# A change to a kernel

A Trainium2 kernel in raw Bass. Each change is traced through the code before it is run; then its result is given, and at the end why.

## The inputs

From the reference program:

~~~python
D_MODEL = 1024
BATCH = 1
SEQ = 512
DEPTH = 1
DEC_BATCH = 1
DEC_SEQ = 1024
PAST_LEN = 128
D_RWKV = 512
RWKV_HEAD = 64
RWKV_HEADS = D_RWKV // RWKV_HEAD
W_LORA = 32
A_LORA = 32
G_LORA = 96
GN_EPS = 64e-5
C_CONV = 512
CONV_W = 31
LN_EPS = 1e-5
N_BRANCHES = 2
N_EXPERTS = 16
D_FF_EXPERT = 1024
CAPACITY_FACTOR = 2
RMS_EPS = 1e-6
RWKV_COLS = 3 * D_RWKV + 2 * W_LORA + 2 * A_LORA + G_LORA
IN_COLS = RWKV_COLS + 2 * C_CONV + N_BRANCHES * D_MODEL
kernel_name = "hybrid_rwkv7_conformer_ec_moe_encoder"
_drawn_inputs = setup_inputs
def setup_inputs(seed: int = 0) -> dict:
    key = jax.random.key(seed)
    ks = jax.random.split(key, 32)
    L, D, E, F = DEPTH, D_MODEL, N_EXPERTS, D_FF_EXPERT
    f32 = jnp.float32
    nrm = lambda k, shape, s: jax.random.normal(k, shape, f32) * s
    return {
        "x_prompt": nrm(ks[0], (BATCH, SEQ, D), 1.0),
        "x_sample": nrm(ks[1], (DEC_BATCH, DEC_SEQ, D), 1.0),
        "norm_mix": 1.0 + nrm(ks[2], (L, D), 0.05),
        "w_in": nrm(ks[3], (L, D, IN_COLS), D ** -0.5),
        "shift_mu_prev": jax.random.uniform(ks[4], (L, RWKV_COLS), f32, 0.0, 0.5),
        "shift_mu_next": jax.random.uniform(ks[5], (L, RWKV_COLS), f32, 0.0, 0.5),
        "decay_w0": jax.random.uniform(ks[6], (L, 2, D_RWKV), f32, -5.0, -1.0),
        "decay_up": nrm(ks[7], (L, 2, W_LORA, D_RWKV), 0.1),
        "iclr_a0": nrm(ks[8], (L, 2, D_RWKV), 0.1),
        "iclr_up": nrm(ks[9], (L, 2, A_LORA, D_RWKV), 0.1),
        "gate_up": nrm(ks[10], (L, G_LORA, D_RWKV), G_LORA ** -0.5),
        "k_k": 0.85 + nrm(ks[11], (L, D_RWKV), 0.05),
        "k_a": 1.0 + nrm(ks[12], (L, D_RWKV), 0.05),
        "r_k": nrm(ks[13], (L, RWKV_HEADS, RWKV_HEAD), 0.1),
        "lnx_w": 1.0 + nrm(ks[14], (L, D_RWKV), 0.05),
        "lnx_b": nrm(ks[15], (L, D_RWKV), 0.02),
        "w_o_rwkv": nrm(ks[16], (L, D_RWKV, D), D_RWKV ** -0.5),
        "dw_kernel": nrm(ks[17], (L, CONV_W, C_CONV), CONV_W ** -0.5),
        "dw_bias": nrm(ks[18], (L, C_CONV), 0.02),
        "conv_ln_w": 1.0 + nrm(ks[19], (L, C_CONV), 0.05),
        "conv_ln_b": nrm(ks[20], (L, C_CONV), 0.02),
        "w_o_conv": nrm(ks[21], (L, C_CONV, D), C_CONV ** -0.5),
        "w_out": nrm(ks[22], (L, D, D), D ** -0.5),
        "norm_ffn": 1.0 + nrm(ks[23], (L, D), 0.05),
        "router_w": nrm(ks[24], (L, D, E), D ** -0.5),
        "router_b": nrm(ks[25], (L, E), 0.01),
        "exp_w_gate": nrm(ks[26], (L, E, D, F), D ** -0.5),
        "exp_w_up": nrm(ks[27], (L, E, D, F), D ** -0.5),
        "exp_w_down": nrm(ks[28], (L, E, F, D), F ** -0.5),
        "norm_final": 1.0 + nrm(ks[29], (D,), 0.05),
    }
def setup_inputs(seed=0):
    import zlib
    import numpy as np
    out = dict(_drawn_inputs(seed))
    spreads = {}
    factors = {'decay_up': 4.592,
     'iclr_a0': 3.725,
     'k_k': 3.644,
     'k_a': 2.898,
     'lnx_w': 3.434,
     'lnx_b': 7.835,
     'dw_bias': 4.051,
     'conv_ln_b': 5.72,
     'router_b': 25.484,
     'conv_ln_w': 3.485,
     'norm_ffn': 2.703}
    for name, (base, spread) in spreads.items():
        noise = np.random.default_rng([zlib.crc32(name.encode()), seed]).standard_normal(out[name].shape)
        drawn = base * np.exp(spread * noise) if base else spread * noise
        out[name] = __import__('jax').numpy.asarray(drawn.astype(out[name].dtype))
    for name, factor in factors.items():
        out[name] = (out[name] * factor).astype(out[name].dtype)
    return out
~~~

## The kernel

This version passes the check below. Parts that the changes do not touch are left out, as marked.

~~~python
import numpy as np
import concourse.bass as bass
from concourse import mybir
from contextlib import ExitStack
F32 = mybir.dt.float32
U32 = mybir.dt.uint32
F32R = mybir.dt.float32r
ALU = mybir.AluOpType
ACT = mybir.ActivationFunctionType
AXIS = mybir.AxisListType
P = 128
D = 1024
KD = D // P
# ... lines 14 to 29 left out
CAP = [2 * T_PROMPT // E, 2 * T_SAMPLE // E]
# ... lines 31 to 71 left out
        after = t[:, None] > t[None, :] if d == 0 else t[:, None] < t[None, :]
# ... lines 73 to 187 left out
AHEAD, RING, LEVELS = 4, 5, 2
# ... lines 189 to 243 left out
def scan_front(nc, a, g):
# ... lines 245 to 354 left out
    def invert_first(dve, ch):
        tt = nc.vector.tensor_tensor
        dve.wait_ge(e.l_g[0], 16 * 4)
        low, x = e.GB[0], e.XB[0][:, :, 1, :]
        ch.link(tt(x, low[:], mk("eye", 0, BASE * BASE).rearrange("p (r c) -> p r c", c=BASE), ALU.add))
        for q in range(BASE - 2, 0, -1):
            right = BASE - 1 - q
            part = e.outer_v[:, 0:q, 0:right]
            ch.link(tt(part, low[:, 0:q, q:q + 1].to_broadcast([P, q, right]),
# ... lines 364 to 370 left out
def project(nc, a, g, block, e):
    with ExitStack() as ctx:
# ... lines 373 to 376 left out
        w_high = [sb(f"w_high{j}", [P, KD * P], F32R) for j in range(2)]
        w_low = [sb(f"w_low{j}", [P, KD * P], F32R) for j in range(2)]
# ... lines 379 to 409 left out
        up_in, w_in, w_high_done, w_split = sem("p_up_in"), sem("p_w_in"), sem("p_w_high_done"), sem("p_w_split")
# ... lines 411 to 462 left out
        def _(sp):
            def load(t):
                if t >= 1:
                    sp.wait_ge(w_split, t)
# ... lines 467 to 549 left out
        def _(pe):
# ... lines 551 to 564 left out
            def first(t, b, k):
                c = slice(k * P, (k + 1) * P)
                nc.tensor.matmul(bank(t, b)[:], w_high[t][:, c], h_high[:, k, tok(b)],
                                 start=(k == 0), stop=False)
                nc.tensor.matmul(bank(t, b)[:], w_high[t][:, c], h_low[:, k, tok(b)], start=False, stop=False)
                return nc.tensor.matmul(bank(t, b)[:], w_low[t][:, c], h_high[:, k, tok(b)],
# ... lines 571 to 576 left out
            def product(t, k):
                c = slice(k * P, (k + 1) * P)
                for b in range(NB):
                    nc.tensor.matmul(bank(t, b)[:], w_high[t % 2][:, c], h_high[:, k, tok(b)],
                                     start=(k == 0), stop=False)
                for b in range(NB):
                    nc.tensor.matmul(bank(t, b)[:], w_high[t % 2][:, c], h_low[:, k, tok(b)],
                                     start=False, stop=False)
                for b in range(NB):
                    mm = nc.tensor.matmul(bank(t, b)[:], w_low[t % 2][:, c], h_high[:, k, tok(b)],
# ... lines 587 to 635 left out
            for b in range(NB):
                for t in range(2):
                    if b == 0:
                        pe.wait_ge(w_split, t + 1)
# ... lines 640 to 669 left out
            for t in range(2, N_TILES):
                pe.wait_ge(w_split, t + 1)
# ... lines 672 to 685 left out
        def _(pool):
            tt = nc.gpsimd.tensor_tensor
            def low(t):
                pool.wait_ge(w_high_done, t + 1)
                tt(w_low[t % 2][:], w[:], w_high[t % 2][:].bitcast(F32), ALU.subtract).then_inc(w_split, 1)
            def h_rest(b):
                for n in (1, 2):
                    pool.wait_ge(h_high_done, 4 * b + n + 1)
                    c = slice(2 * n, 2 * n + 2)
                    tt(h_low[:, c, tok(b)], x[b][:, c, :], h_high[:, c, tok(b)].bitcast(F32), ALU.subtract)\
                        .then_inc(h_low_p, 1)
            def exclusive(p):
                pool.wait_ge(v_scan, p + 1)
                tt(f0, f2, f0, ALU.subtract).then_inc(l_excl, 1)
# ... lines 700 to 711 left out
            low(0)
            h_rest(0)
            low(1)
            h_rest(1)
            h_rest(2)
            for s in range(1, N_TILES + 1):
                if s + 1 < N_TILES:
                    low(s + 1)
# ... lines 720 to 724 left out
        def _(act):
            def load(t):
                act.wait_ge(w_split, t)
                act.dma_start(w[:], a["w_in"][ORDER[t], :, :]).then_inc(w_in, 16)
            def high(t):
# ... lines 730 to 732 left out
                nc.scalar.activation(w_high[t % 2][:], w[:], ACT.Copy).then_inc(w_high_done, 1)
# ... lines 734 to 901 left out
        def _(dve):
# ... lines 903 to 909 left out
            def low(b, n):
                dve.wait_ge(h_high_done, 4 * b + n + 1)
                c = slice(2 * n, 2 * n + 2)
                tt(h_low[:, c, tok(b)], x[b][:, c, :], h_high[:, c, tok(b)].bitcast(F32), ALU.subtract)\
                    .then_inc(h_low_v, 1)
# ... lines 915 to 922 left out
            for b in range(NB):
                dve.wait_ge(rooted, b + 1)
                scale(b, range(0, 4))
                low(b, 0)
                scale(b, range(4, KD))
                low(b, 3)
            dve.wait_ge(up_split, 1)
            for r in (seg[1], seg[3]):
                tt(up_parts[r, :, :, :, :], up[r, :, :, :, :], up_parts[r, :, :, :, :].bitcast(F32), ALU.subtract)\
# ... lines 932 to 935 left out
            def rank_rest():
                r = rank_rest_rows
                for n in range(2):
                    for d in range(2):
                        dve.wait_ge(rank_high, 2 * n + d + 1)
                        tt(rank[n][d][r, :], dup[r, n, d, :], rank[n][d][r, :].bitcast(F32), ALU.subtract)\
# ... lines 942 to 1062 left out
MIX_TILES = 2 * KD
QT = BLK // P
def scan(nc, a, g, block, e):
    with ExitStack() as ctx:
# ... lines 1067 to 1460 left out
        def _(pool):
# ... lines 1462 to 1464 left out
            def invert(m, half=None):
# ... lines 1466 to 1474 left out
                low, x, scratch = GB[s][r, :, :], XB[s][r, :, 1, :], outer[r, :, :]
                ch.link(tt(x, low, eye[r, :, :], ALU.add))
                for q in range(BASE - 2, 0, -1):
                    right = BASE - 1 - q
                    part = scratch[:, 0:q, 0:right]
                    ch.link(tt(part, low[:, 0:q, q:q + 1].to_broadcast([n, q, right]),
# ... lines 1481 to 1688 left out
def mixing(nc, a, g):
    SLOTS = MIX_TILES * NB
    SEG = 2 * E
    with ExitStack() as ctx:
# ... lines 1693 to 1695 left out
        w_high = [sb(f"x_w_high{j}", [P, D], F32R) for j in range(2)]
        w_low = [sb(f"x_w_low{j}", [P, D], F32R) for j in range(2)]
# ... lines 1698 to 1705 left out
        sq = [sb(f"x_sq{i}", [P, BLK]) for i in range(CT)]
        ya, lnw, lnb = g.ya, g.lnw, g.lnb
        yb = [sb(f"x_yb{j}", [P, DR]) for j in range(2)]
        vt = [sb(f"x_vt{j}", [P, DR]) for j in range(QT)]
        x = [sb(f"x_x{j}", [P, D]) for j in range(2)]
        h = [sb(f"x_h{j}", [P, D]) for j in range(2)]
        norm = sb("x_norm", [P, D])
        sg, gup = sb("x_sg", [GLORA, BLK]), sb("x_gup", [GLORA, DR])
        small = [sb(f"x_small{j}", [P, 4, HEADS]) for j in range(QT)]
        rw, rb = sb("x_rw", [P, KD, E]), sb("x_rb", [P, E])
        lgt = sb("x_lgt", [P, BLK])
        rw_wide, add_groups = sb("x_rw_wide", [P, KD, 2 * E]), sb("x_add_groups", [P, E])
        lg, aff = sb("x_lg", [P, QT, E]), sb("x_aff", [P, QT, E])
        rs = sb("x_rs", [P, 6, QT])
        score, score_p = sb("x_score", [48, BLK]), sb("x_score_p", [48, BLK // 2])
        top, top_p = sb("x_top", [48, CAP[1]]), sb("x_top_p", [48, CAP[0]])
        place, place_p = sb("x_place", [48, CAP[1]], U32), sb("x_place_p", [48, CAP[0]], U32)
        first, first_p = sb("x_first", [48, CAP[1]]), sb("x_first_p", [48, 2 * CAP[0]])
        pick, pick_p = sb("x_pick", [48, CAP[1]]), sb("x_pick_p", [48, CAP[0]])
        diff, diff_p = sb("x_diff", [48, CAP[1]]), sb("x_diff_p", [48, CAP[0]])
        rest, rest_p = sb("x_rest", [48, CAP[1]]), sb("x_rest_p", [48, CAP[0]])
        w_in = [sem(f"x_w_in{j}") for j in range(2)]
        g_in, x0_in = [sem(f"x_g_in{j}") for j in range(3)], [sem(f"x_x0_in{j}") for j in range(3)]
        y_in, yb_in = [sem(f"x_y_in{j}") for j in range(QT)], [sem(f"x_yb_in{j}") for j in range(2)]
        sg_in, gup_in, cv_in, c_in = (sem(f"x_{n}") for n in ("sg_in", "gup_in", "cv_in", "c_in"))
        x_stored, h_stored = [sem(f"x_x_stored{j}") for j in range(2)], [sem(f"x_h_stored{j}") for j in range(2)]
        w_high_done, w_split, tiles, halves = (sem(f"x_{n}") for n in ("w_high_done", "w_split", "tiles", "halves"))
        ab_read, mixed, m_high_done, m_split, x_done = (
            sem(f"x_{n}") for n in ("ab_read", "mixed", "m_high_done", "m_split", "x_done"))
        p_sum, p_weighed, p_shifted = sem("x_p_sum"), sem("x_p_weighed"), sem("x_p_shifted")
        centred, squared, summed, rooted, normed, extra, done, gate, turned, y_high_done, y_split = (
            sem(f"x_{n}") for n in ("centred", "squared", "summed", "rooted", "normed", "extra", "done", "gate",
                                    "turned", "y_high_done", "y_split"))
        c_mean, c_centred, c_squared, c_var, c_rooted, c_normed, c_silu, c_high_done, c_split = (
            sem(f"x_c_{n}") for n in ("mean", "centred", "squared", "var", "rooted", "normed", "silu", "high_done",
                                      "split"))
        scored, lg_copied, lg_turned, x_turned, x_squared, x_copied, x_summed, x_rooted, h_done = (
            sem(f"x_{n}") for n in ("scored", "lg_copied", "lg_turned", "x_turned", "x_squared", "x_copied",
                                    "x_summed", "x_rooted", "h_done"))
        shifted, exped, weighed, aff_t, filled, picked, picked_t, kept = (
            sem(f"x_{n}") for n in ("shifted", "exped", "weighed", "aff_t", "filled", "picked", "picked_t", "kept"))
        inverted, x_scaled = sem("x_inverted"), sem("x_x_scaled")
        x_tile_squared, x_folded, x_table = sem("x_x_tile_squared"), sem("x_x_folded"), sem("x_x_table")
        junk = sb("x_junk", [P, 1])
        rw_done, dve_step = sem("x_rw_done"), sem("x_dve_step")
        tok = lambda n: slice(MIX_ORDER[n] * BLK, (MIX_ORDER[n] + 1) * BLK)
        rows = lambda n, q: slice(MIX_ORDER[n] * BLK + q * P, MIX_ORDER[n] * BLK + (q + 1) * P)
        cols = lambda q: slice(q * P, (q + 1) * P)
        heads = lambda v: v[:].rearrange("p (h c) -> p h c", c=HD)
        each = lambda v: v.unsqueeze(2).to_broadcast([P, HEADS, HD])
        gates = g.gates.rearrange("(s k p) t -> s k p t", s=2, p=P)
        ab_bank = lambda j: (g.bank[2 * (j % 2)], g.bank[2 * (j % 2) + 1])
        out_bank = lambda o: g.bank[o % 4]
        small_bank, turn_bank = g.bank[4], g.bank[6]
        gate_bank = lambda q: g.bank[(5, 7)[q % 2]]
        x_bank = g.banks[:, 5 * BLK:7 * BLK]
        score_bank = g.bank[7]
# ... lines 1763 to 1768 stand in the diff
        squares_at = lambda j: (range(j - KD - 3, j - KD - 2) if KD + 3 <= j < MIX_TILES - 1 else
                                range(4, KD - 1) if j == MIX_TILES - 1 else ())
        with nc.Block() as block:
            @block.sync
            def _(sp):
                def load_w(s):
                    if s >= 2:
                        sp.wait_ge(w_split, s - 1)
                    sp.dma_start(w[s % 2][:], a["w_mix"][s % MIX_TILES, :, :]).then_inc(w_in[s % 2], 16)
                def load_gates(i):
                    if i >= 3:
                        sp.wait_ge(m_split, i - 2)
                    n, j = divmod(i, KD)
                    sp.dma_start(ga[i % 3][:], gates[0, j, :, tok(n)]).then_inc(g_in[i % 3], 16)
                    sp.dma_start(gb[i % 3][:], gates[1, j, :, tok(n)]).then_inc(g_in[i % 3], 16)
                def load_x0(i):
                    if i >= 3:
                        sp.wait_ge(x_done, i - 2)
                    n, o = divmod(i, KD)
                    sp.dma_start(x0[i % 3][:], a["xT"][:, o, tok(n)]).then_inc(x0_in[i % 3], 16)
                def load_y(n, q):
                    sp.wait_ge(turned, later(n, q) + 1)
                    sp.dma_start(ya[q][:], g.y_dram[0, rows(n, q), :]).then_inc(y_in[q], 16)
                    sp.dma_start(vt[q][:], g.v_tok[rows(n, q), :]).then_inc(y_in[q], 16)
                def load_yb(n, q):
                    t = later(n, q)
                    if t >= 2:
                        sp.wait_ge(p_sum, t - 1)
                    sp.dma_start(yb[q % 2][:], g.y_dram[1, rows(n, q), :]).then_inc(yb_in[q % 2], 16)
                def load_sg(n):
                    if n >= 1:
                        sp.wait_ge(gate, QT * n)
                    sp.dma_start(sg[:], g.sg_dram[:, tok(n)]).then_inc(sg_in, 16)
                def load_cv(n):
                    sp.wait_ge(c_split, CT * n)
                    sp.dma_start(cv[:], g.conv_dram[:, :, tok(n)]).then_inc(cv_in, 16)
                def store_x(n, q):
                    sp.wait_ge(x_copied, QT * n + q + 1)
                    sp.dma_start(g.xacc[rows(n, q), :], x_at(n, q)).then_inc(x_stored[q % 2], 16)
                def store_h(n, q):
                    sp.wait_ge(h_done, QT * n + q + 1)
                    sp.dma_start(g.h2[rows(n, q), :], h[q % 2][:]).then_inc(h_stored[q % 2], 16)
                load_sg(0)
                sp.dma_start(gup[:], a["gate_up"]).then_inc(gup_in, 16)
                load_w(0)
                load_w(1)
                load_gates(0)
                load_gates(1)
                for s in range(SLOTS):
                    n, j = divmod(s, MIX_TILES)
                    if s + 2 < SLOTS:
                        load_w(s + 2)
                    if j < KD and KD * n + j + 2 < NB * KD:
                        load_gates(KD * n + j + 2)
                    if KD + 1 <= j < KD + 6:
                        load_x0(KD * n + j - KD + 2)
# ... lines 1825 to 1828 left out
                        store_h(n - 1, j - 2)
                    if n + 1 < NB:
                        if j == 0:
                            load_cv(n + 1)
                        if j == 3:
                            load_sg(n + 1)
                        if 1 <= j < 1 + QT:
                            load_y(n + 1, j - 1)
                        if j in (1, 2, 4, 5):
                            load_yb(n + 1, (1, 2, 4, 5).index(j))
                for q in range(QT):
                    store_x(NB - 1, q)
                for q in range(QT):
                    store_h(NB - 1, q)
                for j in range(2):
                    sp.wait_ge(x_stored[j], 16 * QT * NB // 2)
                    sp.wait_ge(h_stored[j], 16 * QT * NB // 2)
            @block.gpsimd
            def _(pool):
                tt = nc.gpsimd.tensor_tensor
                def low(s):
                    pool.wait_ge(w_high_done, s + 1)
                    tt(w_low[s % 2][:], w[s % 2][:], w_high[s % 2][:].bitcast(F32), ALU.subtract).then_inc(w_split, 1)
                def both(n, q):
                    t = later(n, q)
                    pool.wait_ge(y_in[q], 32 * n)
                    pool.wait_ge(yb_in[q % 2], 16 * (t // 2 + 1))
                    tt(ya[q][:], ya[q][:], yb[q % 2][:], ALU.add).then_inc(p_sum, 1)
                def weigh(n, q):
                    t = later(n, q)
                    pool.wait_ge(normed, t + 1)
                    tt(ya[q][:], ya[q][:], lnw[:], ALU.mult).then_inc(p_weighed, 1)
                def shift_extra(n, q):
                    pool.wait_ge(extra, later(n, q) + 1)
                    tt(vt[q][:], vt[q][:], lnb[:], ALU.add).then_inc(p_shifted, 1)
                def conv_low(n, i):
                    pool.wait_ge(c_high_done, CT * n + i + 1)
                    tt(c_low[:, i, :], cv[:, i, :], c_high[:, i, :].bitcast(F32), ALU.subtract).then_inc(c_split, 1)
                def x_norm(n, q):
                    t = QT * n + q
                    pool.wait_ge(x_copied, t + 1)
                    pool.wait_ge(inverted, QT * n + 1)
                    pool.wait_ge(h_stored[q % 2], 16 * (t // 2))
                    tt(h[q % 2][:], x_at(n, q), rs[:, 2, q:q + 1].to_broadcast([P, D]), ALU.mult).then_inc(x_scaled, 1)
                    pool.wait_ge(x_scaled, q + 1)
                    tt(h[q % 2][:], h[q % 2][:], norm[:], ALU.mult).then_inc(h_done, 1)
                def fold_square(o):
                    pool.wait_ge(x_tile_squared, o + 1)
                    if o >= 2:
                        pool.wait_ge(x_folded, o - 1)
                    tt(sq[3][:], sq[3][:], square_at(o)[:], ALU.add).then_inc(x_folded, 1)
                pool.dma_start(rw[:], a["router_w"]).then_inc(c_in, 16)
                pool.dma_start(rb[:], a["router_b"].to_broadcast([P, E])).then_inc(c_in, 16)
                pool.dma_start(norm[:], a["norms"][0:1, :].to_broadcast([P, D])).then_inc(c_in, 16)
                for i in range(CT):
                    conv_low(0, i)
                low(0)
# ... lines 1886 to 1892 stand in the diff
                            both(n + 1, j - 3)
                        if 5 <= j < 5 + QT:
                            shift_extra(n + 1, j - 5)
                        if KD + 1 <= j < KD + 1 + QT:
                            weigh(n + 1, j - KD - 1)
                    else:
                        for o in squares_at(j):
                            if o >= 1:
                                fold_square(o)
                pool.wait_ge(c_in, 48)
                for q in range(QT):
                    x_norm(NB - 1, q)
            @block.tensor
            def _(pe):
                def gate_up(n, q):
                    pe.wait_ge(sg_in, 16 * (n + 1))
                    if n == 0 and q == 0:
                        pe.wait_ge(gup_in, 16)
                    if q >= 2:
                        pe.wait_ge(done, QT * n + q - 1)
                    elif n >= 2:
                        pe.wait_ge(*((x_copied, QT * (n - 1)) if q == 0 else (filled, n - 1)))
                    elif n == 1:
                        pe.wait_ge(done, QT * n - 1 + q)
                    nc.tensor.matmul(gate_bank(q)[:], sg[:, cols(q)], gup[:], start=True, stop=True).then_inc(gate, 1)
                def turn(n, q):
                    t = QT * n + q
                    pe.wait_ge(done, t + 1)
                    if q == 0 and n >= 2:
                        pe.wait_ge(x_copied, QT * (n - 1))
                    if t >= 1:
                        pe.wait_ge(y_split, t)
                    for hp in range(HP):
                        mm = nc.tensor.transpose(turn_bank[:, cols(hp)], ya[q][:, cols(hp)], g.c("ident"))
                    mm.then_inc(turned, 1)
                def mean(n):
                    pe.wait_ge(cv_in, 16 * n)
                    if n >= 2:
                        pe.wait_ge(lg_copied, n - 1)
                    for i in range(CT):
                        mm = nc.tensor.matmul(small_bank[:], g.c("ones"), cv[:, i, :], start=(i == 0),
                                              stop=(i == CT - 1))
                    mm.then_inc(c_mean, 1)
                def var(n):
                    pe.wait_ge(c_centred, CT * n)
                    for i in range(CT):
                        pe.wait_ge(c_squared, later(n, i) + 1)
                        mm = nc.tensor.matmul(small_bank[:], g.c("ones"), sq[i][:], start=(i == 0), stop=(i == CT - 1))
                    mm.then_inc(c_var, 1)
                def logits(n, half):
                    pe.wait_ge(x_done, KD * n + 4 * half + 4)
                    if half == 0:
                        pe.wait_ge(c_rooted, min(n + 1, NB - 1))
                        if n == NB - 1:
                            pe.wait_ge(lg_copied, NB - 1)
                    for group in range(4):
# ... lines 1949 to 2001 left out
                def product(out, s, at, high, low, first, last, k):
                    c = slice(at * P, (at + 1) * P)
                    nc.tensor.matmul(out[:], w_high[s % 2][:, c], high[:, k, :], start=first, stop=False)
                    nc.tensor.matmul(out[:], w_high[s % 2][:, c], low[:, k, :], start=False, stop=False)
                    return nc.tensor.matmul(out[:], w_low[s % 2][:, c], high[:, k, :], start=False, stop=last)
                def branch_c(s, n, j):
                    pe.wait_ge(w_split, s + 1)
# ... lines 2009 to 2023 left out
                def out(s, n, o):
                    pe.wait_ge(w_split, s + 1)
# ... lines 2026 to 2050 left out
                for s in range(SLOTS):
# ... lines 2052 to 2090 left out
            def _(act):
                def high(s):
# ... lines 2093 to 2095 left out
                    nc.scalar.activation(w_high[s % 2][:], w[s % 2][:], ACT.Copy).then_inc(w_high_done, 1)
# ... lines 2097 to 2194 left out
                for s in range(SLOTS):
                    n, j = divmod(s, MIX_TILES)
                    more, back = n + 1 < NB, n >= 1
                    if s >= 1 and s + 1 < SLOTS:
                        high(s + 1)
                    if 1 <= j <= KD:
                        mix_high(n, j - 1)
                    if back:
                        if j == 1:
                            logits_out(n - 1)
                        if 1 <= j < 1 + QT:
                            x_square(n - 1, j - 1)
                            x_copy(n - 1, j - 1)
                            x_root(n - 1, j - 1)
                        if j == 5:
                            exponent(n - 1)
                    if more:
                        if j == 3:
                            conv_squares(n + 1)
                        if j == 5:
                            conv_root(n + 1)
                        if 12 <= j < 12 + QT:
                            y_top(n + 1, j - 12)
                        if KD + 1 <= j < KD + 1 + QT:
                            root(n + 1, j - KD - 1)
                        if KD <= j < KD + QT:
                            square(n + 1, j - KD)
                        if j == 7:
                            conv_silu(n + 1)
                        if j == KD + 1:
                            conv_high(n + 1)
                    else:
                        if j == KD:
                            roots_table()
                        for o in squares_at(j):
                            tile_square(o)
                n = NB - 1
                tile_square(KD - 1)
                logits_out(n)
                roots()
                exponent_table()
                end_copy(0)
                end_copy(1)
                exponent(n)
                end_copy(2)
                end_copy(3)
            @block.vector
            def _(dve):
                ch = Chain(dve, dve_step)
                tt, ts, stt = nc.vector.tensor_tensor, nc.vector.tensor_scalar, nc.vector.scalar_tensor_tensor
                def mix(n, j):
                    i = KD * n + j
                    out_a, out_b = ab_bank(j)
                    dve.wait_ge(halves, i + 1)
                    dve.wait_ge(g_in[i % 3], 32 * (i // 3 + 1))
                    ch.count(tt(gb[i % 3][:], out_b[:], gb[i % 3][:], ALU.mult))
                    dve.wait_ge(tiles, MIX_TILES * n + j + 1)
                    tt(ga[i % 3][:], out_a[:], ga[i % 3][:], ALU.mult).then_inc(ab_read, 1)
# ... lines 2253 to 2258 stand in the diff
                    tt(m_low[:, j, :], ga[i % 3][:], m_high[:, j, :].bitcast(F32), ALU.subtract).then_inc(m_split, 1)
                def add_x(n, o):
                    i = KD * n + o
                    dve.wait_ge(tiles, MIX_TILES * n + KD + o + 1)
                    dve.wait_ge(x0_in[i % 3], 16 * (i // 3 + 1))
                    if n >= 1 and o == 0:
                        dve.wait_ge(x_turned, QT * n)
                        dve.wait_ge(scored, n)
                    tt(xt[:, o, :], out_bank(o)[:], x0[i % 3][:], ALU.add).then_inc(x_done, 1)
                def centre(n, q):
                    dve.wait_ge(p_sum, later(n, q) + 1)
                    ch.link(nc.vector.tensor_reduce(small[q][:, 0, :], heads(ya[q]), AXIS.X, ALU.add))
                    stt(heads(ya[q]), each(small[q][:, 0, :]), -1.0 / HD, heads(ya[q]), ALU.mult, ALU.add)\
                        .then_inc(centred, 1)
                def variance(n, q):
                    dve.wait_ge(squared, later(n, q) + 1)
                    nc.vector.tensor_reduce(small[q][:, 1, :], heads(sq[q]), AXIS.X, ALU.add).then_inc(summed, 1)
                def normalise(n, q):
                    t = later(n, q)
                    dve.wait_ge(rooted, t + 1)
                    ch.link(nc.vector.reciprocal(small[q][:, 3, :], small[q][:, 2, :]))
                    tt(heads(ya[q]), heads(ya[q]), each(small[q][:, 3, :]), ALU.mult).then_inc(normed, 1)
                def add_bonus(n, q):
                    at = QT * MIX_ORDER[n] + q
                    dve.wait_ge(y_in[q], 32 * n)
                    tt(heads(vt[q]), heads(vt[q]), each(g.bonus[:, at, :]), ALU.mult).then_inc(extra, 1)
                def finish(n, q):
                    if n >= 1:
                        dve.wait_ge(p_weighed, later(n, q) + 1)
                        dve.wait_ge(p_shifted, later(n, q) + 1)
                        ch.link(tt(ya[q][:], ya[q][:], vt[q][:], ALU.add))
                    dve.wait_ge(gate, QT * n + q + 1)
                    tt(ya[q][:], gate_bank(q)[:], ya[q][:], ALU.mult).then_inc(done, 1)
                def y_rest(n, q):
                    dve.wait_ge(y_high_done, QT * n + q + 1)
                    tt(y_low[:, :, cols(q)], turn_bank.rearrange("p (h c) -> p h c", c=P),
                       y_high[:, :, cols(q)].bitcast(F32), ALU.subtract).then_inc(y_split, 1)
                def conv_centre(n):
                    dve.wait_ge(c_mean, n)
                    for i in range(CT):
                        stt(cv[:, i, :], small_bank[:], -1.0 / CC, cv[:, i, :], ALU.mult, ALU.add).then_inc(c_centred, 1)
                def conv_invert(n):
                    dve.wait_ge(c_rooted, n)
                    ch.link(nc.vector.reciprocal(cinv[:], cinv[:]))
                def conv_normalise(n, lo, hi):
                    for i in range(lo, hi):
                        tt(cv[:, i, :], cv[:, i, :], cinv[:], ALU.mult).then_inc(c_normed, 1)
                def conv_low(n, i):
                    dve.wait_ge(c_high_done, CT * n + i + 1)
                    tt(c_low[:, i, :], cv[:, i, :], c_high[:, i, :].bitcast(F32), ALU.subtract).then_inc(c_split, 1)
                def inverts():
                    t = QT * (NB - 1) + 1
                    dve.wait_ge(x_summed, 1)
                    ch.link(nc.vector.tensor_copy(rs[:, 0, :], sum_bank[:, 0:QT]))
                    dve.wait_ge(x_summed, 2)
                    tt(rs[:, 0, :], last_bank[:, 0:QT], rs[:, 0, :], ALU.add).then_inc(x_squared, 1)
                    dve.wait_ge(x_rooted, t)
# ... lines 2316 to 2326 left out
                def soften(n):
# ... lines 2328 to 2333 left out
                    tt(lg[:], lg[:], per(3), ALU.subtract).then_inc(shifted, 1)
# ... lines 2335 to 2340 left out
                    dve.wait_ge(aff_t, n + 1)
                    if n < NB - 1:
                        ins = nc.vector.tensor_copy((score[tail, :], score[lead, :])[n], score_bank[0:E, :])
                    else:
                        half = BLK // 2
                        nc.vector.tensor_copy(score_p[lead, :], score_bank[0:E, 0:half])
                        ins = nc.vector.tensor_copy(score_p[tail, :], score_bank[0:E, half:BLK])
                    ins.then_inc(filled, 1)
                def pick_eight(values, best, where, r, m):
                    c = slice(8 * m, 8 * m + 8)
                    ch.link(nc.vector.max(best[r, c], values[r, :]))
                    ch.link(nc.vector.max_index(where[r, c], best[r, c], values[r, :]))
                    ch.link(nc.vector.match_replace(values[r, :], best[r, c], values[r, :], -1.0))
                def join(best, where, first, pick, rest, diff, here, far, width):
                    back = slice(None, None, -1)
                    slots = where.shape[1]
                    twice = lambda v: v.unsqueeze(1).to_broadcast([E, first.shape[1] // slots, slots])
                    places = first[here, :].rearrange("p (x c) -> p x c", c=slots)
                    ch.link(nc.vector.tensor_copy(first[pairs, 0:slots], where[pairs, :]))
                    ch.link(nc.vector.tensor_copy(rest[here, :], best[far, :]))
                    ch.link(tt(pick[here, :], best[here, :], rest[here, back], ALU.is_ge))
                    ch.link(tt(best[here, :], best[here, :], rest[here, back], ALU.max))
                    ch.link(nc.vector.tensor_copy(rest[here, :], first[far, 0:slots]))
                    ch.link(stt(diff[here, :], rest[here, back], float(width), first[here, 0:slots], ALU.add, ALU.subtract))
                    ch.link(tt(diff[here, :], diff[here, :], pick[here, :], ALU.mult))
                    stt(places, twice(rest[here, back]), float(width), twice(diff[here, :]), ALU.add, ALU.subtract)\
                        .then_inc(picked, 1)
                def keep(n):
                    dve.wait_ge(picked_t, 2 - n)
                    r = slice(0, CAP[n])
                    if n == 0:
                        ts(g.pair[:], score_bank[:, E:2 * E], 2.0, g.c("pair_sum", HD, 1), ALU.mult, ALU.add)
                    nc.vector.tensor_copy(g.gate[r, n, :], score_bank[r, 0:E])
                    ts(g.index[r, n, :], score_bank[r, E:2 * E], float(T_PROMPT * n), None, ALU.add).then_inc(kept, 1)
                pairs, lead, tail = slice(0, 48), slice(0, E), slice(SEG, SEG + E)
                dve.wait_ge(g.s_const, 32)
                finish(0, 0)
                finish(0, 1)
                for q in range(2, QT):
                    y_rest(0, q - 2)
                    finish(0, q)
                y_rest(0, 2)
                y_rest(0, 3)
                dve.wait_ge(c_in, 48)
                ch.link(nc.vector.memset(rw_wide[:], 0.0))
                tt(rw_wide[:, :, 0:E], rw[:], g.vec[:, VEC["norm_ffn"][0]:VEC["norm_ffn"][0] + KD].unsqueeze(2)
                   .to_broadcast([P, KD, E]), ALU.mult).then_inc(rw_done, 1)
                nc.vector.tensor_reduce(add_groups[:], g.c("ident").rearrange("p (g e) -> p e g", g=4)[:, 0:E, :], AXIS.X,
                                        ALU.add).then_inc(rw_done, 1)
                nc.vector.memset(score[:], -1.0)
                ch.link(nc.vector.memset(score_p[:], -1.0))
                for s in range(SLOTS):
                    n, j = divmod(s, MIX_TILES)
                    more, back = n + 1 < NB, n >= 1
                    if j == 0 and back:
                        add_x(n - 1, KD - 1)
                    elif 1 <= j <= KD:
# ... lines 2398 to 2403 stand in the diff
                        if 1 <= j < 1 + QT:
                            x_invert(n - 1, j - 1)
                            x_norm(n - 1, j - 1)
                        if j == 4:
                            soften(n - 1)
                        if j == 5:
                            weights(n - 1)
                        if j == 7:
                            fill(n - 1)
                    if more:
                        if j == 3:
                            conv_centre(n + 1)
                        if j == 5:
                            conv_invert(n + 1)
                        if j in (6, 7):
                            conv_normalise(n + 1, 2 * (j - 6), 2 * (j - 6) + 2)
                        if 4 <= j < 4 + QT:
                            add_bonus(n + 1, j - 4)
                        at = j - KD
                        if 4 <= at < 4 + QT:
                            y_rest(n + 1, at - 4)
                        if 1 <= at <= QT:
                            variance(n + 1, at - 1)
                        if 0 <= at < QT:
                            centre(n + 1, at)
                        if 1 <= at <= QT:
                            normalise(n + 1, at - 1)
                        if 2 <= at < 2 + QT:
                            finish(n + 1, at - 2)
                        if at in (6, 7):
                            for i in range(2):
                                conv_low(n + 1, 2 * (at - 6) + i)
                    elif j >= KD:
                        rounds = range(3 * (j - KD), min(3 * (j - KD) + 3, CAP[1] // 8))
                        dve.wait_ge(filled, n)
                        for m in rounds:
                            pick_eight(score, top, place, pairs, m)
                        if j == MIX_TILES - 2:
                            join(top, place, first, pick, rest, diff, tail, lead, BLK)
                        if j == MIX_TILES - 1:
                            keep(1)
                n = NB - 1
                add_x(n, KD - 1)
                inverts()
                soften(n)
                weights(n)
                fill(n)
                dve.wait_ge(filled, NB)
                for m in range(CAP[0] // 8):
                    pick_eight(score_p, top_p, place_p, pairs, m)
                join(top_p, place_p, first_p, pick_p, rest_p, diff_p, lead, tail, BLK // 2)
                keep(0)
                dve.wait_ge(kept, 2)
def experts(nc, a, g):
    SLOTS = CAP[0] + CAP[1]
    UNITS, RING = 12, 6
    with ExitStack() as ctx:
# ... lines 2461 to 2463 left out
        w_high = [sb(f"e_w_high{n}", [P, 2048], F32R) for n in range(RING)]
        w_low = [sb(f"e_w_low{n}", [P, 2048], F32R) for n in range(RING)]
# ... lines 2466 to 2468 left out
        xt = sb("e_xt", [P, KD, 2, SLOTS], F32R)
        hid_parts = sb("e_hid_parts", [P, KD, 2 * SLOTS], F32R)
        fold = sb("e_fold", [CAP[0], D])
        hid = [sb(f"e_hid{j}", [P, SLOTS]) for j in range(2)]
        sums = [sb(f"e_sums{j}", [P, 2, SLOTS]) for j in range(2)]
        act_ = [sb(f"e_act{j}", [P, SLOTS]) for j in range(2)]
# ... lines 2475 to 2483 left out
        w_high_done, w_split = sem("e_w_high_done"), sem("e_w_split")
# ... lines 2485 to 2500 left out
        with nc.Block() as block:
            @block.sync
            def _(sp):
                def load(e):
                    for n in range(UNITS):
                        if not isinstance(e, int) or n >= RING:
                            apart(sp, g, w_split, e * UNITS + (n - RING + 1))
# ... lines 2508 to 2513 left out
                for t in range(NT):
                    if t % 2 == 0:
                        sp.wait_ge(w_split, LAST * UNITS + RING + t // 2 + 1)
# ... lines 2517 to 2555 left out
            def _(pe):
# ... lines 2557 to 2560 left out
                def turn(e, q):
# ... lines 2562 to 2565 left out
                    for half in range(2):
                        k, at = q + half * KD // 2, half * SLOTS
                        nc.tensor.transpose(g.bank[4 + q][:, at:at + CAP[1]], xe[1][:, k * P:(k + 1) * P],
                                            g.c("ident"))
                    both = g.bank[4 + q][:, 0:2 * SLOTS].rearrange("p (x c) -> p x c", x=2)[:, :, CAP[1]:SLOTS]
                    nc.tensor.transpose(both, tokens_p[:, q * P:(q + 1) * P], g.c("ident")).then_inc(turned, 1)
                def feed(e):
                    for f in range(FT):
                        u = 2 * (f // 2)
                        if f % 2 == 0:
                            apart(pe, g, w_split, e * UNITS + (u + 2))
# ... lines 2577 to 2582 left out
                        for side in range(2):
# ... lines 2584 to 2586 left out
                            for k in range(KD):
                                wide = (out[:, 0:2 * SLOTS], c(w_high[n], k),
                                        xt[:, k, :, :].rearrange("p s c -> p (s c)"))
                                narrow = (out[:, 0:SLOTS], c(w_low[n], k), xt[:, k, 0, :])
# ... lines 2591 to 2597 left out
                def down(e, f):
                    if f == 0:
                        apart(pe, g, scaled, e * 4)
                    if f % 2 == 0:
                        apart(pe, g, w_split, e * UNITS + (8 + f // 2 + 1))
# ... lines 2603 to 2605 left out
                    for half in range(2):
                        product(g.bank[2 + half][:], (hid_parts[:, f, 0:CAP[1]], hid_parts[:, f, SLOTS + CAP[0]:2 * SLOTS]),
                                (w_high[u][:, at[half]], w_low[u][:, at[half]]), f == 0, f == FT - 1)
                    both = hid_parts[:, f, CAP[1]:SLOTS + CAP[0]]
                    for half in range(2):
                        nc.tensor.matmul(g.bank[half][:], both, w_high[u][:, at[half]], start=(f == 0), stop=False)
                        mm = nc.tensor.matmul(g.bank[half][:], both, w_low[u][:, at[half]], start=False,
# ... lines 2613 to 2630 left out
            def _(act):
                def weights_high(e, n):
# ... lines 2633 to 2639 left out
                    nc.scalar.activation(w_high[n % RING][:], w[n % RING][:], ACT.Copy).then_inc(w_high_done, 1)
                def hidden_high(e, f):
                    act.wait_ge(hid_done, e * FT + (f + 1))
                    nc.scalar.activation(hid_parts[:, f, 0:SLOTS], hid[f % 2][:], ACT.Copy).then_inc(hid_high_done, 1)
                def tokens_high(e, q):
                    act.wait_ge(turned, e * 4 + (q + 1))
                    nc.scalar.activation(xt[:, q::KD // 2, 0, :],
                                         g.bank[4 + q][:, 0:2 * SLOTS].rearrange("p (k c) -> p k c", k=2),
# ... lines 2648 to 2672 left out
                def expert(e, more=True):
                    for f in range(FT):
                        act.wait_ge(up_done, e * FT + (f + 1))
                        act.wait_ge(hid_done, e * FT + (f - 1 if f >= 2 else 0))
                        for side in range(2):
                            nc.scalar.activation(sums[f % 2][:, side, :],
                                                 g.bank[4 + 2 * (f % 2) + side][:, SLOTS:2 * SLOTS], ACT.Copy)\
# ... lines 2680 to 2719 left out
            def _(dve):
# ... lines 2721 to 2725 left out
                def weights_low(e, n):
                    dve.wait_ge(w_high_done, e * UNITS + (n + 1))
                    tt(w_low[n % RING][:], w[n % RING][:], w_high[n % RING][:].bitcast(F32), ALU.subtract)\
                      .then_inc(w_split, 1)
                def hidden_low(e, f):
                    dve.wait_ge(hid_high_done, e * FT + (f + 1))
                    for lo, hi, to in ((0, CAP[1], SLOTS + CAP[0]), (CAP[1], SLOTS, SLOTS)):
                        ins = tt(hid_parts[:, f, to:to + hi - lo], hid[f % 2][:, lo:hi],
                                 hid_parts[:, f, lo:hi].bitcast(F32), ALU.subtract)
                    ins.then_inc(hid_split, 1)
                def tokens_low(e, q):
                    dve.wait_ge(x_high, e * 4 + (q + 1))
                    part = lambda low: xt[:, q::KD // 2, low, :]
                    tt(part(1), g.bank[4 + q][:, 0:2 * SLOTS].rearrange("p (k c) -> p k c", k=2),
                       part(0).bitcast(F32), ALU.subtract)\
# ... lines 2741 to 2803 left out
                def expert(e, more=True):
                    if more:
                        rows(e + 1)
                    for f in range(FT):
                        for side in range(2):
                            dve.wait_ge(copied, e * 2 * FT + (2 * f + side + 1))
                            half = sums[f % 2][:, side, :]
                            ins = tt(half, g.bank[4 + 2 * (f % 2) + side][:, 0:SLOTS], half, ALU.add)
# ... lines 2812 to 2931 left out
~~~

## The check

Each version is built for the chip and then run in the instruction-level simulator with its race detector on. The run must end, and the outputs must be finite and agree with the reference within bounds. A version can fail by a data race, a semaphore race, a deadlock, NaN or inf, wrong values, a read of memory that it has not written, or a refusal by the build. The simulator fills memory that was never written with NaN and refuses most reads of bytes that still belong to an earlier tile.

## Change 1, to the kernel above

~~~diff
--- before.py
+++ after.py
@@ -1763,6 +1763,7 @@
         spare = cv[:].rearrange("p i t -> p (i t)")
         x_at = lambda n, q: x[q % 2][:] if n < NB - 1 or q < 2 else spare[:, (q - 2) * D:(q - 1) * D]
         later = lambda n, q: QT * (n - 1) + q
+        by_pool = lambda s: s >= SLOTS - KD + 1
         end_bank = lambda q: g.banks[:, (q % 2) * 2 * BLK:(q % 2 + 1) * 2 * BLK]
         sum_bank, last_bank = g.bank[5], g.bank[6]
         square_at = lambda o: sq[3] if o == 0 else sq[(o - 1) % 3]
@@ -1886,7 +1887,9 @@
                 low(1)
                 for s in range(SLOTS):
                     n, j = divmod(s, MIX_TILES)
-                    if s >= 1 and s + 1 < SLOTS:
+                    if s + 1 < SLOTS and by_pool(s + 1):
+                        if not by_pool(s):
+                            pool.wait_ge(w_split, s + 1)
                         low(s + 1)
                     if n + 1 < NB:
                         if 3 <= j < 3 + QT:
@@ -2253,6 +2256,9 @@
                     ch.wait()
                     dve.wait_ge(ab_read, i + 1)
                     tt(ga[i % 3][:], ga[i % 3][:], gb[i % 3][:], ALU.add).then_inc(mixed, 1)
+                def low(s):
+                    dve.wait_ge(w_high_done, s + 1)
+                    tt(w_low[s % 2][:], w[s % 2][:], w_high[s % 2][:].bitcast(F32), ALU.subtract).then_inc(w_split, 1)
                 def mix_low(n, j):
                     i = KD * n + j
                     dve.wait_ge(m_high_done, i + 1)
@@ -2398,6 +2404,8 @@
                         mix(n, j - 1)
                     elif j > KD:
                         add_x(n, j - KD - 1)
+                    if s >= 1 and s + 1 < SLOTS and not by_pool(s + 1):
+                        low(s + 1)
                     if 1 <= j <= KD:
                         mix_low(n, j - 1)
                     if back:
~~~

### Trace

1. Hunks in order.
- `by_pool = lambda s: s >= SLOTS - KD + 1` is new. It is a host-side test only.
- Pool loop: `low(s + 1)` is kept only where `by_pool(s + 1)`, with one new wait on `w_split`.
- DVE gains `low(s)`: it reads `w[s % 2]` and `w_high[s % 2]`, writes `w_low[s % 2]`, waits `w_high_done` and increments `w_split`.
- DVE loop: `low(s + 1)` comes after `mix`/`add_x` and before `mix_low`.

2. Is each slot split once? Three blocks of 512 tokens give NB = 3, MIX_TILES = 16 and SLOTS = 48, so `by_pool` starts at 41. Pool's prologue does 0 and 1. DVE does s + 1 for s = 1..39, which is 2..40. Pool then does 41..47 at s = 40..46. That makes 48 increments with no gap or duplicate.

3. Is the DVE instruction legal? All three operands are SBUF tiles of P partitions, starting at partition 0. The F32R output with `.bitcast(F32)` on the subtrahend has the form already used in DVE's `mix_low`. No PSUM or new space is involved.

4. Can DVE's `low(s)` overwrite `w_low[s % 2]` while PE still reads slot s-2? Its wait is `w_high_done, s + 1`, the same one Pool used. `high(s)` overwrites `w_high[s % 2]`, which the same PE slot reads; its waits at 2093-2095 are left out. The order is therefore inherited from ACT and is not weakened. The reload of `w` still waits `w_split, s - 1`.

5. Handover from DVE to Pool. At s = 40 `by_pool(41)` holds and `by_pool(40)` does not, so Pool waits `w_split, 41`. Slots 0..40 supply exactly 41 increments, so `low(40)` has completed. Pool's increment for 41 cannot stand in for it. From s = 41 all increments come from Pool. `low(40)` is issued by DVE at s = 39, which does not depend on Pool's slot 41.

6. Handover from Pool to DVE. There is no explicit wait here. Could DVE's `low(2)` increment before Pool's `low(1)`? The count would reach 2 with slot 1 unsplit, satisfying PE's `w_split, 2` and SP's `load_w(3)` too early. `low(2)` needs `high(2)`. That needs `load_w(2)`, which waits only `w_split, 1`. DVE at s = 1 first runs `mix(0, 0)`, which waits `halves` 1 and `tiles` 1. So the question is whether `tiles` = 1 lies behind PE's `w_split, 2`.

7. PE's `branch_c(s, n, j)` holds `pe.wait_ge(w_split, s + 1)`, and `halves` is counted apart from `tiles`. `ab_bank` gives j = 0 and j = 1 different bank pairs, so `branch_c` for slot 1 can precede the second half of slot 0. If PE does so, `tiles` = 1 implies `w_split` >= 2 from Pool's 0 and 1 alone, since DVE cannot yet have added, and the handover is closed. The PE order at 2026-2050 and 2052-2090 is left out, so this remains the open point.

8. Could DVE's new wait on ACT form a cycle? At s, `mix` waits `tiles` = s for 1 <= j <= 8, and `add_x` waits the same count for the other j, so PE's slot s-1 is already required. ACT must also have finished its slot s-1 work. Its `square` (j = 8 + q) pairs with `centre` in the same slot, `root` (9 + q) with `variance`, `conv_silu` (7) with `conv_normalise` (6, 7), `exponent` (5) with `soften` (4), and `y_top` (12 + q) follows `finish` (10 + q). All are DVE work no later than slot s-1. No cycle appears.

9. SP side: `load_w(s + 1)` is issued at SP slot s-1 and waits `w_split, s`, given by DVE at s-1. SP's earlier `load_gates` at j waits `m_split` = 8n + j, given by `mix_low` at DVE slot j. That is after `low(s + 1)`, whose weights were loaded one SP slot before. `store_h(n - 1, j - 2)` follows `x_norm` at DVE j-1. `load_x0` at j = 9 needs `add_x` of that slot, issued before `low`. The last trip, `low(40)` at s = 39, j = 7, follows the same pattern.

10. DVE's chain: `low` reads nothing that DVE wrote in `mix`, and `mix_low` keeps its own `m_high_done` wait. Pool's `both`, `weigh` and `shift_extra` keep their waits and run earlier.

11. Weighing: counts, operands, deadlock paths and the late handover close. The riskiest access is DVE's `low(2)` beside Pool's `low(1)`, closed by `dve.wait_ge(tiles, MIX_TILES * n + j + 1)` provided PE takes slot 1's `branch_c` before completing slot 0. The separate `halves` count makes that likely. A pass is forecast, with a semaphore race as the alternative.

Verdict before the run: it passes the check (chance of passing: 66 in 100).

### Result

The version passed the check. It also gave the right result on a Trainium2 chip.

## Why change 1 passed

A near version failed with a semaphore race:

~~~text
SemaphoreRace: Pool (I-16138) increments semaphore 125:x_w_split from 41 to 42 and is not ordered after SP (I-16023)'s wait for it >= 41, which can be met by DVE (I-18927) (incremented it to 41) and also by this update: on hardware the wait may pass after either.
~~~

From that version to this one:

~~~diff
--- before.py
+++ after.py
@@ -1889,4 +1889,6 @@
                     n, j = divmod(s, MIX_TILES)
                     if s + 1 < SLOTS and by_pool(s + 1):
+                        if not by_pool(s):
+                            pool.wait_ge(w_split, s + 1)
                         low(s + 1)
                     if n + 1 < NB:
~~~

The weak point is the handover of `w_split` from DVE to Pool. With `by_pool = lambda s: s >= SLOTS - KD + 1`, SLOTS = 48 and KD = 8, DVE's last split is `low(40)`, issued in its loop at s = 39, and Pool resumes with `low(41)` at s = 40. The two slots use different halves of `w`, `w_high` and `w_low`. Pool's own wait, `w_high_done, s + 1`, does not say that DVE has finished.

The near version lacks only `if not by_pool(s):` and `pool.wait_ge(w_split, s + 1)`. Its message names SP's wait for `x_w_split` >= 41, which matches `load_w(42)`, the load that waits `w_split, s - 1`. DVE's increment or Pool's unordered one could meet that wait. If Pool's came first, SP could reload `w[0]` while DVE still read it in `low(40)`. That consequence follows from the code; not run.

In this version Pool waits for 41 at s = 40. The splits of slots 0 to 40 give exactly 41 increments, so Pool can increment only after DVE's increment to 41, and cannot stand in for it. The rule, that an increment which a wait did not count must be ordered after that wait or after the increments that it counted, fits the message. The guard is needed once, because Pool alone increments from then on.

The trace in hindsight. Step 5 decided it: the wait for 41 and "Pool's increment for 41 cannot stand in for it" are the real cause of the pass, though step 11 ranked the early handover as the riskier place.

Step 9 is false in "waits `w_split`, s, given by DVE at s-1". `load_w(s + 1)` does wait for s, but that count is completed by `low(s - 1)`, which DVE issues at its slot s-2. The slip errs on the safe side.

Steps 4 and 7 rested on left-out lines: the waits in ACT's `high`, and PE's order of slots 0 and 1. The pass settles that the checker finds no race at either place and no deadlock. It does not show which left-out line does the ordering.

To carry over. When increments of one counting semaphore move between engines partway through a loop, check at each handover that the new engine's first increment is ordered after the old engine's last, or after each wait that the old engine's increments are to meet; separate buffers and the same final count do not ensure that.
